# A change to a kernel

A Trainium2 kernel in raw Bass. Each change is traced through the code before it is run; then its result is given, and at the end why.

## The inputs

From the reference program:

~~~python
D_MODEL = 1024
BATCH = 1
SEQ = 128
DEPTH = 2
DEC_BATCH = 1
DEC_SEQ = 512
PAST_LEN = 128
GRID_W = 64
N_MIXERS = 2
N_DA = (DEPTH + 1) // 2
N_ML = DEPTH // 2
DA_HEADS = 8
DA_DK = 64
DA_DV = 2 * DA_DK
DA_QK = DA_HEADS * 2 * DA_DK
DA_V = DA_HEADS * DA_DV
ML_HEADS = 4
ML_DK = D_MODEL // 2 // ML_HEADS
ML_DV = D_MODEL // ML_HEADS
ML_QK = ML_HEADS * ML_DK
ML_V = ML_HEADS * ML_DV
ML_GATES = 2 * 2 * ML_HEADS
ML_IN = 2 * ML_QK + 2 * ML_V + ML_GATES
ML_CHUNK = 64
CONV_W = 3
D_FF = 2816
Q_BLOCK = 128
ROPE_THETA = 10000.0
ALPHA = (2 * DEPTH) ** 0.25
BETA = (8 * DEPTH) ** -0.25
EPS = 1e-5
kernel_name = 'hybrid_diffattn_mlstm_dit_step'
~~~

The reference program's inputs, by name, type and shape:

~~~text
x_prompt: float32 [1, 128, 1024]
x_sample: float32 [1, 512, 1024]
c: float32 [1, 1024]
cache_k: float32 [1, 1, 128, 8, 2, 64]
cache_v: float32 [1, 1, 128, 8, 128]
state_C: float32 [1, 1, 2, 4, 128, 256]
state_n: float32 [1, 1, 2, 4, 128]
state_m: float32 [1, 1, 2, 4]
c_ctx: float32 [1024]
ada_w: float32 [2, 1024, 6144]
ada_b: float32 [2, 6144]
ln_g: float32 [2, 2, 1024]
ln_b: float32 [2, 2, 1024]
da_w_qkv: float32 [1, 1024, 3072]
da_lam: float32 [1, 4, 64]
da_subln: float32 [1, 128]
da_w_o: float32 [1, 1024, 1024]
ml_w_in: float32 [1, 1024, 3088]
ml_conv_w: float32 [1, 3, 1024]
ml_conv_b: float32 [1, 1024]
ml_b_gate: float32 [1, 16]
ml_norm_w: float32 [1, 4, 256]
ml_w_out: float32 [1, 1024, 1024]
ffn_w_up: float32 [2, 1024, 5632]
ffn_conv_w: float32 [2, 3, 5632]
ffn_conv_b: float32 [2, 5632]
ffn_w_down: float32 [2, 2816, 1024]
~~~

## The kernel

This version passes the check below. Parts that the changes do not touch are left out, as marked.

~~~python
import math
from contextlib import ExitStack
import numpy as np
import concourse.bass as bass
from concourse import mybir
F32 = mybir.dt.float32
F32R = mybir.dt.float32r
ALU = mybir.AluOpType
ACT = mybir.ActivationFunctionType
AX = mybir.AxisListType
P = 128
D = 1024
KT = D // P
CTX, LAT = 128, 512
PAST = 128
C0, L0 = 1, CTX + 2
TP = 644
# ... lines 18 to 24 left out
DEPTH = 2
ALPHA = (2 * DEPTH) ** 0.25
# ... lines 27 to 30 left out
NMOD = 6 * KT
AS = KT
NA = DEPTH * NMOD // AS
BUILD = 3
# ... lines 35 to 58 left out
SPANS = ((C0, C0 + CTX, 0), (L0, L0 + LAT, 1))
def hybrid_step(nc, a, o):
    ctx = ExitStack()
    with ctx:
# ... lines 63 to 66 left out
        def sem(name):
            return ctx.enter_context(nc.semaphore(name))
        X = sb("X", [P, KT, TP])
        Hh = sb("Hh", [P, KT, TP], F32R)
        Hl = sb("Hl", [P, KT, TP], F32R)
# ... lines 72 to 80 left out
        la = sb("la", [P, KT, 2])
        lb = sb("lb", [P, KT, 2])
# ... lines 83 to 90 left out
        h32 = [h32t[:, k, :] for k in range(2)]
# ... lines 92 to 100 left out
        with ExitStack() as s:
            awr = [sb(f"awr{k}", [P, 2, 512], F32, s) for k in range(AS)]
            ahi = [sb(f"ahi{k}", [P, 2, 512], F32R, s) for k in range(AS // 2)]
            alo = [sb(f"alo{k}", [P, 2, 512], F32R, s) for k in range(AS // 2)]
# ... lines 105 to 182 left out
            mS = ps("mS", [P, 2, 512], s)
            mT = ps("mT", [P, 2, 512], s)
            mO = ps("mO", [P, 2, 512], s)
        vec_in, xin, const_in, perm_in, rope_in, ckv_in = (
            sem(n) for n in ("vec_in", "xin", "const_in", "perm_in", "rope_in", "ckv_in"))
        w_landed = [sem(f"w_landed{k}") for k in range(2)]
        w_hi, w_lo = sem("w_hi"), sem("w_lo")
        tile_done = sem("tile_done")
        pj_copied = sem("pj_copied")
# ... lines 192 to 198 stand in the diff
        h32_ready, h_hi, h_ready = sem("h32_ready"), sem("h_hi"), sem("h_ready")
        o_ready, x_ready = sem("o_ready"), sem("x_ready")
        sx_ready, mu_done, d_ready, sq_ready, ss_ready, va_done, sd_ready = (
            sem(n) for n in ("sx_ready", "mu_done", "d_ready", "sq_ready", "ss_ready", "va_done", "sd_ready"))
        conv_ready, silu_ready, prod_ready, g_hi, g_ready = (
            sem(n) for n in ("conv_ready", "silu_ready", "prod_ready", "g_hi", "g_ready"))
        out_done, y_ready = sem("out_done"), sem("y_ready")
        lam_prod, lam_exp = sem("lam_prod"), sem("lam_exp")
        sc_done, nmax_ready, exp_ready, att_ready = (sem(n) for n in ("sc_done", "nmax_ready", "exp_ready", "att_ready"))
        t_full, t_free = sem("t_full"), sem("t_free")
        at_hi = sem("at_hi")
        roped, qk_hi, qk_ready, v_hi = (sem(n) for n in ("roped", "qk_hi", "qk_ready", "v_hi"))
        kv_out = [sem("k_out"), sem("v_out")]
        ck_split, sc_part = sem("ck_split"), sem("sc_part")
        ckc_hi = sem("ckc_hi")
        o_full, o_free, osq_ready, onorm, o32_clear = (
            sem(n) for n in ("o_full", "o_free", "osq_ready", "onorm", "o32_clear"))
        (wg_in, tri_in, wgh_ready, wg_ready, ax_ready, ln_ready, lf_ready, mt_full,
         mt_free, dg_ready, ms_done, ma_ready, mk_ready, mm_ready, me_ready, mat_hi,
         mo_full, mo_free, msq_ready, mconv, msilu, mq_hi, mk_scaled, mc_hi,
         c0_in, c0_split, mv_hi, dw_ready, ws_ready, c_out, mout_done) = (
            sem(n) for n in (
# ... lines 221 to 227 left out
        def loop(eng, n, body):
            with eng.Fori(0, n) as i:
                body(i)
        @block.sync
        def _(sp):
            sp.dma_start(vec[:, :], a["vecs"]).then_inc(vec_in, 16)
            sp.dma_start(ident[:, :], a["mats"][:, 0]).then_inc(const_in, 16)
            def load(src, pair, k, width, first=False):
                if not first:
                    sp.wait_ge(w_lo, 2 * pair + k - 1)
                sp.dma_start(wraw[k][:, 0:width], src).then_inc(w_landed[k], 16)
            def load_mod():
                w = a["w_ada"]
                for u in range(AS):
                    sp.dma_start(awr[u][:, :, :].rearrange("p a n -> p (a n)"), w[u]).then_inc(aw_landed[u], 16)
# ... lines 243 to 249 stand in the diff
            def load_run(w, base, n, width, at=0):
                def body(i):
                    for k in range(2):
                        load(w[bass.ds(2 * i + k + at, 1)].rearrange("a p n -> p (a n)"), base // 2 + i, k, width)
                loop(sp, n // 2, body)
            load_mod()
            sp.dma_start(perm[:, :], a["mats"][:, 1]).then_inc(perm_in, 16)
            sp.dma_start(rope[:, :, :], a["rope"]).then_inc(rope_in, 16)
            for k in range(2):
# ... lines 259 to 268 left out
            sp.wait_ge(h_ready, 2 * KT + 1)
            sp.dma_start(wgf[:, :, :], a["w_gate"]).then_inc(wg_in, 16)
            sp.dma_start(tri[:, :, :], a["mats"][:, 2:4]).then_inc(tri_in, 16)
            sp.dma_start(mask[:, 3 * P:5 * P].rearrange("p (a b) -> p a b", a=2), a["mats"][:, 4:6]).then_inc(tri_in, 16)
# ... lines 273 to 275 left out
            sp.dma_start(o["state_n"], nst[:, :, :].rearrange("p d h -> p (d h)")).then_inc(out_done, 16)
            sp.dma_start(o["state_m"].rearrange("(a c) -> a c", a=1), mst[0:1, :, :].rearrange("p d h -> p (d h)")).then_inc(out_done, 16)
            for j in range(KT):
                sp.wait_ge(y_ready, j + 1)
                sp.dma_start(o["yT"][:, j], X[:, j, :]).then_inc(out_done, 16)
            sp.wait_ge(out_done, 16 * (KT + 2))
            for w in range(2):
                sp.wait_ge(kv_out[w], 16 * DA_HEADS)
            sp.wait_ge(c_out, 32 * ML_HEADS)
        @block.gpsimd
        def _(pool):
            nc.gpsimd.memset(ones[:, :], 1.0)
            nc.gpsimd.memset(mean_w[:, :], 1.0 / D).then_inc(ones_ready, 1)
            def split_run(base, n, width):
                def body(i):
                    for k in range(2):
                        pool.wait_ge(w_hi, base + 2 * i + k + 1)
# ... lines 293 to 304 stand in the diff
                    split_run(b + 2 * (1 - half), 2 * GH - 2 * (1 - half), D)
                    split_run(b + 2 * GH, KT, WMAX)
            def output_lo(src, h_inst):
                def body(j):
                    pool.wait_ge(h_hi, KT * h_inst + j + 1)
                    lo, x, hi = (t[:, bass.ds(j, 1), :].rearrange("p a t -> p (a t)") for t in (Hl, src, Hh))
                    nc.gpsimd.tensor_tensor(lo, x, hi.bitcast(F32), ALU.subtract).then_inc(o_ready, 1)
# ... lines 312 to 318 stand in the diff
            output_lo(O32, 1)
            split_run(U_WO + 2, KT, D)
            residual(0)
            split_ffn(U_FFN0)
            split_run(U_MLIN, 2, D)
            residual(1)
            split_run(U_MLIN + 2, 6 * ML_HEADS, D)
            output_lo(O32m, 4)
            split_run(U_MLOUT + 2, KT, D)
# ... lines 328 to 330 left out
        def _(pe):
            mm = nc.tensor.matmul
            def tile(pair, k, ks, n_k=KT, src=None, pairs=1, read=None):
                v = 2 * pair + k
                hi, lo = src or (Hh, Hl)
                out = pj[k if pairs == 2 else 0]
                if ks[0] == 0:
                    pe.wait_ge(w_lo, v + 1)
                    if read is None and (not isinstance(v, int) or v > 0):
# ... lines 340 to 356 left out
            def modulation():
                pe.wait_ge(cond_ready, 1)
                def turn_rows(n, slot):
                    pe.wait_ge(row_copied, n + 1)
                    for q in range(4):
                        at = 4 * n + q
                        if isinstance(n, int):
                            out = (pmod0 if at < 2 * KT else pmod1)[:, at, :]
                        else:
                            out = pmod1[:, bass.ds(at, 1), :].rearrange("p a b -> p (a b)")
                        last = mm(out, arow[slot][:, q * P:(q + 1) * P], pick[0:4, :], start=True, stop=True)
                    last.then_inc(row_turned, 1)
                def body(i):
                    for c in range(2):
                        n = 2 * i + c
                        if not isinstance(i, int) or i > 0:
# ... lines 373 to 379 stand in the diff
                                              start=(kp + r + part == 0), stop=(kp == KT // 2 - 1 and r + part == 2))
                            last.then_inc(aw_used, 1)
                        if not isinstance(i, int) or n > 0:
                            turn_rows(n - 1, 1 - c)
                for i in range(3):
                    body(i)
                with pe.Fori(3, NA) as i:
                    body(i)
                turn_rows(2 * NA - 1, 1)
# ... lines 389 to 399 left out
            def ffn(layer, base, h_inst):
                for half in range(2):
# ... lines 402 to 407 left out
                    if half == 0:
                        first_pair(b // 2, KT, h_ready, KT * h_inst)
# ... lines 410 to 421 left out
            modulation()
            def unit(m, c):
                return 3 * m + c // 2, c % 2
            def scores(idx, h, par, i):
                if not isinstance(idx, int) or idx > 0:
# ... lines 427 to 443 left out
            def t_wait(use):
                if not isinstance(use, int) or use > 0:
# ... lines 446 to 457 left out
            def values_ctx(h, par):
                pe.wait_ge(t_free, 3 + 9 * h + 1)
                if not isinstance(h, int) or h > 0:
# ... lines 461 to 486 left out
            def step(m, par, first=False, last=False):
# ... lines 488 to 508 left out
                if not last:
                    swap(vq, u + 3, h32[0])
# ... lines 511 to 517 left out
                if not last:
                    swap(vq + 1, u + 6, h32[1])
# ... lines 520 to 525 left out
            pe.wait_ge(h_ready, KT)
            tile(0, 0, FULL)
            pe.wait_ge(perm_in, 16)
            swap(0, 0, h32[0])
            tile(0, 1, FULL)
            swap(1, 1, h32[1])
# ... lines 532 to 551 left out
            def m_wait(use):
                if not isinstance(use, int) or use > 0:
                    pe.wait_ge(mt_free, use)
            flatT = mT[:, :, :].rearrange("p a b -> p (a b)")
            def gates():
                pe.wait_ge(wg_ready, 1)
                for i in range(5):
                    c0 = L0 + i * P if i < 4 else C0
                    for j in range(KT):
                        for n, (x, w) in enumerate(((Hh, wgh), (Hh, wgl), (Hl, wgh))):
# ... lines 562 to 581 left out
            def m_scores(h, s, i):
                pe.wait_ge(mk_ready, h + 1)
                if not isinstance(h, int) or h + s > 0:
# ... lines 585 to 604 left out
            def m_turn_k(use):
                m_wait(use)
                nc.tensor.transpose(flatT[:, 0:P], h32[1][:, C0:C0 + CTX], ident[:, :]).then_inc(mt_full, 1)
            def m_values(h, part, use):
                pe.wait_ge(mt_free, use + 1)
                if not isinstance(h, int) or h + part > 0:
# ... lines 611 to 671 left out
            pe.wait_ge(h_ready, KT * 3)
# ... lines 673 to 682 left out
        def _(act):
            fn = nc.scalar.activation
            def split(pair, k, width=D, guard=True):
# ... lines 686 to 688 left out
                nc.scalar.copy(whi[k][:, 0:width], wraw[k][:, 0:width]).then_inc(w_hi, 1)
            def evac(pair, k, dst, pairs=1):
                act.wait_ge(tile_done, 2 * pair + k + 1)
                nc.scalar.copy(dst.rearrange("p (a b) -> p a b", a=2), pj[k if pairs == 2 else 0][:, :, 0:HALF]
                               ).then_inc(pj_copied, 1)
            def h_build(inst, n32):
                for j in range(KT):
                    act.wait_ge(h32_ready, KT * n32 + j + 1)
                    nc.scalar.copy(Hh[:, j, :], h32[j % 2][:, :]).then_inc(h_hi, 1)
            def layer_norm(n):
                for c in range(2):
                    act.wait_ge(d_ready, 2 * n + c + 1)
                    fn(sq[:, :, c * HALF:(c + 1) * HALF], X[:, :, c * HALF:(c + 1) * HALF], ACT.Square).then_inc(sq_ready, 1)
                act.wait_ge(va_done, 2 * n + 2)
                fn(rs[:, :, :], st_va[:, :, 0:HALF], ACT.Sqrt, bias=EPS).then_inc(sd_ready, 1)
            def out_tiles(base, width=D, last_width=D):
# ... lines 705 to 707 left out
                loop(act, KT // 2 - 1, body)
# ... lines 709 to 711 left out
            def ffn(layer, base, last=False):
                for half in range(2):
                    b = base + half * (2 * GH + KT)
                    cnt = (2 * layer + half) * GH
                    def body(i, width=D):
                        if not isinstance(i, int) or cnt + i > 0:
# ... lines 718 to 723 left out
                        fn(fsg[:, :], fcv[0][:, :], ACT.Silu).then_inc(silu_ready, 1)
                        act.wait_ge(prod_ready, cnt + i + 1)
                        g = Gh[:, bass.ds(i, 1), :].rearrange("p a t -> p (a t)") if not isinstance(i, int) else Gh[:, i, :]
                        nc.scalar.copy(g, fpr[:, :]).then_inc(g_hi, 1)
# ... lines 728 to 731 left out
                    b += 2 * GH
                    out_tiles(b, WMAX, 0 if last and half else D)
            act.wait_ge(vec_in, 16)
            fn(cond[:, :, :].rearrange("p a b -> p (a b)"), vec[:, V_COND:V_COND + 2 * KT], ACT.Silu)
            act.drain()
            nc.scalar.copy(condr[:, :, 0:2], cond[:, :, :]).then_inc(cond_hi, 1)
            def modulation(i, build=False):
                for k in range(AS):
                    act.wait_ge(aw_landed[k], 16 * (i + 1))
# ... lines 741 to 752 stand in the diff
            split(0, 0, guard=False)
            def unit(m, c):
                return 3 * m + c // 2, c % 2
            def load_cache(h):
                if not isinstance(h, int) or h > 0:
                    act.wait_ge(ck_split, h)
                hs = bass.ds(h, 1) if not isinstance(h, int) else slice(h, h + 1)
                act.dma_start(ckv[:, 0, :], a["cache_kT"][hs].rearrange("a p n -> p (a n)")).then_inc(ckv_in, 16)
                act.dma_start(ckv[:, 1, :], a["cache_v"][hs].rearrange("a p n -> p (a n)")).then_inc(ckv_in, 16)
            def exps(idx, i):
                act.wait_ge(nmax_ready, idx + 1)
                w = CTX if i == 4 else LAT + PAST
                for m in range(2):
                    last = fn(pr[:, m, 0:w], psS[:, 640 * m:640 * m + w], ACT.Exp, bias=sm[:, 2 + m:3 + m], scale=QSCALE,
                              accum_out=sm[:, 4 + m:5 + m])
                last.then_inc(exp_ready, 1)
            def turned(use, i):
                act.wait_ge(t_full, use + 1)
                if i == 4:
                    nc.scalar.copy(Aph[:, :], psT[:, 0, 0:CTX]).then_inc(at_hi, 1)
                else:
                    nc.scalar.copy(Ah[:, :, i * P:(i + 1) * P], psT[:, :, :].rearrange("p a b -> p (a b)")[:, 0:5 * P].rearrange(
                        "p (c q) -> p c q", c=5)).then_inc(at_hi, 1)
            def copy_kv(pu, h, which, dst):
                if not isinstance(h, int) or h > 0:
# ... lines 778 to 783 left out
                hs = bass.ds(h, 1) if not isinstance(h, int) else slice(h, h + 1)
                act.dma_start(o_[hs].rearrange("a p n -> p (a n)"), dst[:, C0:C0 + CTX]).then_inc(kv_out[which], 16)
            def q_hi(n, par):
                act.wait_ge(roped, 2 * n + 1)
                nc.scalar.copy(Qh[par][:, :], h32[0][:, :]).then_inc(qk_hi, 1)
            def cache_hi(n, par):
                act.wait_ge(ckv_in, 32 * (n + 1))
                nc.scalar.copy(Kh[par][:, L0 + LAT:KW], ckv[:, 0, :])
                nc.scalar.copy(Vh[par][:, 4, :], ckv[:, 1, :]).then_inc(ckc_hi, 1)
            def k_hi(n, par):
                act.wait_ge(roped, 2 * n + 2)
                nc.scalar.copy(Kh[par][:, 0:L0 + LAT], h32[1][:, 0:L0 + LAT]).then_inc(qk_hi, 1)
            def values_hi(use, par):
                act.wait_ge(t_full, use + 1)
                t = psT[:, :, :].rearrange("p a b -> p (a b)")[:, 0:5 * P].rearrange("p (c q) -> p c q", c=5)
                nc.scalar.copy(Vh[par][:, 0:4, :], t[:, 0:4, :])
                nc.scalar.copy(Vh[par][:, 5, :], t[:, 4, :]).then_inc(v_hi, 1)
            def o_tile(h):
                return O32[:, bass.ds(h, 1), :].rearrange("p a t -> p (a t)") if not isinstance(h, int) else O32[:, h, :]
            def output_hi(src, done, tiles, per=1):
                for j in tiles:
                    act.wait_ge(done, j // per + 1)
                    nc.scalar.copy(Hh[:, j, :], src[:, j, :]).then_inc(h_hi, 1)
            def o_out(h, span, w):
                act.wait_ge(o_full, 2 * h + w + 1)
                nc.scalar.copy(o_tile(h)[:, span[0]:span[1]], psO[:, 0:span[1] - span[0]]).then_inc(o_free, 1)
            def step(m, par, last=False):
# ... lines 811 to 826 left out
                if not last:
                    act.wait_ge(qk_ready, 2 * n - 1)
                    evac(*pq[0], h32[0][:, :])
# ... lines 830 to 839 left out
                if not last:
                    q_hi(n, 1 - par)
                    copy_kv(pq[1], n, 0, h32[1])
# ... lines 843 to 854 left out
                fn(ss[:, :], o_tile(h), ACT.Square).then_inc(osq_ready, 1)
# ... lines 856 to 858 left out
                fn(rs[:, :, :], psT[:, :, 0:HALF], ACT.Sqrt, scale=1.0 / P, bias=EPS).then_inc(t_free, 1)
# ... lines 860 to 862 left out
            fn(lam[:, 2:4], lam[:, 0:2], ACT.Exp).then_inc(lam_exp, 1)
            load_cache(0)
            split(0, 1, guard=False)
            evac(0, 0, h32[0][:, :])
            split(1, 0)
            q_hi(0, 0)
            copy_kv((0, 1), 0, 0, h32[1])
# ... lines 870 to 872 left out
            copy_kv((1, 0), 0, 1, v32)
            values_hi(2, 0)
            step(0, 0)
            step(0, 1)
            with act.Fori(1, DA_HEADS // 2 - 1) as m:
                step(m, 0)
                step(m, 1)
            step(DA_HEADS // 2 - 1, 0)
            step(DA_HEADS // 2 - 1, 1, last=True)
# ... lines 882 to 891 stand in the diff
            fn(lft[:, :], lft[:, :], ACT.Exp, scale=-1.0)
            act.drain()
            fn(lft[:, :], lft[:, :], ACT.Ln, bias=1.0).then_inc(ln_ready, 1)
            def m_exps(n, i):
                act.wait_ge(mm_ready, n + 1)
                spans = [(0, P), (0, P)] if i == 4 else [(0, (i + 1) * P), (i * P, LAT)]
                for d, (c0_, c1_) in enumerate(spans):
                    fn(mW[:, d, c0_:c1_], mW[:, d, c0_:c1_], ACT.Exp, bias=msm[:, 2 + d:3 + d])
                fn(msm[:, 8:12], msm[:, 4:8], ACT.Exp).then_inc(me_ready, 1)
            def m_turned(use, i):
                act.wait_ge(mt_full, use + 1)
                t = mT[:, :, :].rearrange("p a b -> p (a b)")
                if i == 4:
                    nc.scalar.copy(mAph[:, :], t[:, 0:P]).then_inc(mat_hi, 1)
                else:
                    c = (i % 2) * P
                    nc.scalar.copy(mAh[:, :, c:c + P], t[:, 0:6 * P].rearrange("p (c q) -> p c q", c=6)).then_inc(mat_hi, 1)
            def m_out(h, part):
                act.wait_ge(mo_full, 3 * h + part + 1)
                at, w = (C0, P) if part == 0 else (L0 + (part - 1) * 2 * P, 2 * P)
                nc.scalar.copy(hO[:, :, at:at + w], mO[:, :, 0:w]).then_inc(mo_free, 1)
            def m_head(h):
# ... lines 914 to 918 left out
                if not isinstance(h, int):
# ... lines 920 to 922 left out
                if not isinstance(h, int):
                    act.wait_ge(c_out, 32 * h)
                act.dma_start(c0[:, :, :], a["state_C"][:, bass.ds(h, 1)].rearrange("p a d n -> p (a d) n")).then_inc(c0_in, 16)
                act.wait_ge(mt_full, u + 1)
                flat = mT[:, :, :].rearrange("p a b -> p (a b)")
                nc.scalar.copy(ab[:, 0, :], flat[:, 0:640]).then_inc(mt_free, 1)
                act.wait_ge(mconv, 2 * h + 1)
                fn(h32[0][:, :], h32[0][:, :], ACT.Silu).then_inc(msilu, 1)
# ... lines 931 to 935 left out
                nc.scalar.copy(ab[:, 1, :], flat[:, 0:640]).then_inc(mt_free, 1)
                nc.scalar.copy(mQh[:, :], h32[0][:, :]).then_inc(mq_hi, 1)
                act.wait_ge(mconv, 2 * h + 2)
                fn(h32[1][:, :], h32[1][:, :], ACT.Silu).then_inc(msilu, 1)
                act.wait_ge(mk_scaled, h + 1)
                nc.scalar.copy(mKh[:, 0:TP - 2], h32[1][:, 0:TP - 2])
                nc.scalar.copy(mKh[:, TP - 2 + P:TP + P], msm[:, 20:22]).then_inc(mq_hi, 1)
                m_exps(5 * h, 4)
                if not isinstance(h, int):
# ... lines 945 to 950 left out
                for w in range(2):
                    act.wait_ge(mt_full, u + 4 + w)
                    t = flat[:, 0:5 * P].rearrange("p (c q) -> p c q", c=5)
                    nc.scalar.copy(vc[:, w * P:(w + 1) * P], t[:, 4, :])
                    nc.scalar.copy(mVh[:, :, w * P:(w + 1) * P], t).then_inc(mv_hi, 1)
                act.wait_ge(c0_in, 16 * (h + 1))
                nc.scalar.copy(mCh[:, :, :], c0[:, :, :]).then_inc(mc_hi, 1)
# ... lines 958 to 961 left out
                fn(sig[:, 0, :].rearrange("p (a b) -> p a b", a=2), pj[0][:, :, 0:HALF], ACT.Sigmoid).then_inc(pj_copied, 1)
# ... lines 963 to 966 left out
                fn(msm[:, 16:18], msm[:, 14:16], ACT.Exp).then_inc(ws_ready, 1)
# ... lines 968 to 973 left out
                nc.scalar.copy(nst[:, :, bass.ds(h, 1)], mT[:, :, MDV:MDV + 1])
                nc.scalar.copy(cst[:, :, :], mT[:, :, 0:MDV]).then_inc(mt_free, 1)
                act.drain()
                for d in range(2):
                    act.dma_start(o["state_C"][bass.ds(4 * d + h, 1)].rearrange("a p n -> p (a n)"), cst[:, d, :]).then_inc(c_out, 16)
                act.wait_ge(tile_done, U_MLIN + 6 * h + 6)
                fn(sig[:, 1, :].rearrange("p (a b) -> p a b", a=2), pj[0][:, :, 0:HALF], ACT.Sigmoid).then_inc(pj_copied, 1)
                m_turned(u + 10, 3)
                m_out(h, 2)
                act.wait_ge(mt_free, u + 12)
                fn(sq2[:, :, :], hO[:, :, :], ACT.Square).then_inc(msq_ready, 1)
                act.wait_ge(mt_full, u + 13)
                fn(rs[:, :, :], mT[:, :, 0:HALF], ACT.Sqrt, scale=1.0 / MDV, bias=EPS).then_inc(mt_free, 1)
            m_head(0)
            with act.Fori(1, ML_HEADS) as h:
                m_head(h)
            split(U_MLOUT // 2, 1)
# ... lines 991 to 997 stand in the diff
        def _(dve):
            tt, ts, stt = nc.vector.tensor_tensor, nc.vector.tensor_scalar, nc.vector.scalar_tensor_tensor
            def col(i, n=1):
                return vec[:, bass.ds(i, n)] if not isinstance(i, int) else vec[:, i:i + n]
            def add_bias(pm, t0, t1):
                b = vec[:, V_ADAB + t0:V_ADAB + t1]
                tt(mods[:, t0:t1, :], pm[:, t0:t1, :], b[:, :, None].to_broadcast([P, t1 - t0, 2]), ALU.add)
                dve.drain()
            def copy_rows(n, slot):
                dve.wait_ge(aw_used, KT // 2 * (n + 1))
                if not isinstance(n, int) or n > 1:
# ... lines 1009 to 1035 stand in the diff
            def coefficients(ln, shift=None, scale=None):
                at = (2 * ln[0] + ln[1]) * KT
                g, b = vec[:, V_LNG + at:V_LNG + at + KT], vec[:, V_LNB + at:V_LNB + at + KT]
                if shift is None:
                    ts(xa[:, :], g, 1.0, None, ALU.mult)
                    ts(xb[:, :], b, 1.0, None, ALU.mult)
                    dve.drain()
                    return
                ts(xa[:, :], g, ALPHA, None, ALU.mult)
                ts(xb[:, :], b, ALPHA, None, ALU.mult)
                ts(la[:, :, :], scale, 1.0, None, ALU.add)
                dve.drain()
                tt(lb[:, :, :], la[:, :, :], b[:, :, None].to_broadcast([P, KT, 2]), ALU.mult)
                dve.drain()
                tt(lb[:, :, :], lb[:, :, :], shift, ALU.add)
                tt(la[:, :, :], la[:, :, :], g[:, :, None].to_broadcast([P, KT, 2]), ALU.mult)
# ... lines 1052 to 1056 left out
            def h_build(inst):
                for k in range(2):
                    clear_pads(h32[k])
                dve.drain()
                def lo(j):
                    dve.wait_ge(h_hi, KT * inst + j + 1)
                    tt(Hl[:, j, :], h32[j % 2][:, :], Hh[:, j, :].bitcast(F32), ALU.subtract).then_inc(h_ready, 1)
                for j in range(KT):
                    if j >= 2:
                        lo(j - 2)
                    dve.drain()
                    for t0, t1, m in SPANS:
                        last = ts(h32[j % 2][:, t0:t1], X[:, j, t0:t1], la[:, j, m:m + 1], lb[:, j, m:m + 1],
                                  ALU.mult, ALU.add)
                    last.then_inc(h32_ready, 1)
                lo(KT - 2)
                lo(KT - 1)
            def gated(base, gate, pairs_of, acc, n):
# ... lines 1075 to 1077 left out
                def body(i):
                    for k in range(2):
                        dve.wait_ge(tile_done, base + 2 * i + k + 1)
                        for bank, c0, c1, at, m in PIECES:
                            x = X[:, bass.ds(2 * i + k, 1), at:at + c1 - c0].rearrange("p a t -> p (a t)")
                            gt = mods[:, bass.ds(gate + 2 * i + k, 1), m]
                            last = stt(out=x, in0=pj[k][:, bank, c0:c1], scalar=gt, in1=x, op0=ALU.mult, op1=ALU.add)
                        last.then_inc(pj_added, 1)
                        dve.drain()
                        if acc:
                            tt(sx[:, 0:TP], sx[:, 0:TP], X[:, bass.ds(2 * i + k, 1), :].rearrange("p a t -> p (a t)"),
                               ALU.add).then_inc(sx_ready, 1)
                            dve.drain()
                loop(dve, KT // 2, body)
            def layer_norm(n):
                dve.wait_ge(mu_done, n + 1)
                for c in range(2):
                    x = X[:, :, c * HALF:(c + 1) * HALF]
                    tt(x, x, st_mu[:, c:c + 1, 0:HALF].to_broadcast([P, KT, HALF]), ALU.subtract).then_inc(d_ready, 1)
                for c in range(2):
                    dve.wait_ge(sq_ready, 2 * n + c + 1)
                    nc.vector.tensor_reduce(ss[:, c * HALF:(c + 1) * HALF], sq[:, :, c * HALF:(c + 1) * HALF].rearrange(
                        "p j t -> p t j"), AX.X, ALU.add).then_inc(ss_ready, 1)
# ... lines 1101 to 1103 left out
                for c in range(2):
                    x = X[:, :, c * HALF:(c + 1) * HALF]
                    tt(x, x, rs[:, c:c + 1, :].to_broadcast([P, KT, HALF]), ALU.mult)
                dve.drain()
            def ffn(layer, base):
# ... lines 1109 to 1112 left out
                for half in range(2):
# ... lines 1114 to 1118 left out
                    def body(i):
                        for k in range(2):
# ... lines 1121 to 1123 left out
                            ts(c[:, :], f[:, 1:TP + 1], tap[1], col(b0 + 2 * i + k), ALU.mult, ALU.add)
                            dve.drain()
                            stt(out=c[:, :], in0=f[:, 0:TP], scalar=tap[0], in1=c[:, :], op0=ALU.mult, op1=ALU.add)
                            dve.drain()
                            stt(out=c[:, :], in0=f[:, 2:TP + 2], scalar=tap[2], in1=c[:, :], op0=ALU.mult,
                                op1=ALU.add).then_inc(conv_ready, 1)
# ... lines 1130 to 1134 left out
                        gh, gl = (g[:, bass.ds(i, 1), :].rearrange("p a t -> p (a t)") for g in (Gh, Gl))
                        tt(gl, fpr[:, :], gh.bitcast(F32), ALU.subtract).then_inc(g_ready, 1)
                    loop(dve, GH, body)
# ... lines 1138 to 1140 left out
            nc.vector.memset(xa[:, :], 0.0).then_inc(pj_added, 1)
            nc.vector.memset(xb[:, :], 0.0).then_inc(pj_added, 1)
            dve.wait_ge(const_in, 16)
            tt(pick[:, :], ident[:, 0:2], ident[:, 2:4], ALU.add)
            dve.wait_ge(cond_hi, 1)
            tt(condr[:, :, 2:4], cond[:, :, :], condr[:, :, 0:2].bitcast(F32), ALU.subtract).then_inc(cond_ready, 1)
            clear_pads(h32[0])
            for i in range(BUILD):
                modulation(i)
# ... lines 1150 to 1158 stand in the diff
            copy_rows(2 * NA - 1, 1)
            dve.wait_ge(row_turned, 2 * NA)
            add_bias(pmod1, 2 * KT, DEPTH * NMOD)
            dve.wait_ge(vec_in, 16)
            lv = vec[:, V_LAM:V_LAM + 4 * DK].rearrange("p (a b) -> p a b", a=4)
            tt(lamp[:, :, :], lv[:, 0:4:2, :], lv[:, 1:4:2, :], ALU.mult)
            dve.drain()
            nc.vector.tensor_reduce(lam[:, 0:2], lamp[:, :, :], AX.X, ALU.add).then_inc(lam_prod, 1)
            ts(lam[:, 6:7], vec[:, V_SUB:V_SUB + 1], 1.0 - LAM_INIT, None, ALU.mult)
# ... lines 1168 to 1170 left out
            stt(out=lam[:, 4:5], in0=lam[:, 3:4], scalar=-LAM_INIT, in1=lam[:, 2:3], op0=ALU.add, op1=ALU.subtract)
            dve.drain()
            def nmax(idx, i):
# ... lines 1174 to 1176 left out
                nc.vector.tensor_reduce(sm[:, 0:2], s_, AX.X, ALU.max)
                dve.drain()
                ts(sm[:, 2:4], sm[:, 0:2], -QSCALE, None, ALU.mult).then_inc(nmax_ready, 1)
            def combine(idx, i):
# ... lines 1181 to 1185 left out
                ts(pr[:, 0, 0:w], pr[:, 0, 0:w], sm[:, 6:7], None, ALU.mult)
                dve.drain()
                stt(out=pr[:, 0, 0:w], in0=pr[:, 1, 0:w], scalar=sm[:, 8:9], in1=pr[:, 0, 0:w], op0=ALU.mult,
                    op1=ALU.add).then_inc(att_ready, 1)
            def turned(idx, i):
                dve.wait_ge(at_hi, idx + 1)
                if i == 4:
                    tt(Apl[:, :], psT[:, 0, 0:CTX], Aph[:, :].bitcast(F32), ALU.subtract).then_inc(t_free, 1)
                else:
                    t = psT[:, :, :].rearrange("p a b -> p (a b)")[:, 0:5 * P].rearrange("p (c q) -> p c q", c=5)
                    tt(Al[:, :, i * P:(i + 1) * P], t, Ah[:, :, i * P:(i + 1) * P].bitcast(F32), ALU.subtract).then_inc(t_free, 1)
            def rotate(use, src):
# ... lines 1198 to 1202 left out
                tt(x, x, sx[:, 0:LAT], ALU.add).then_inc(roped, 1)
                dve.drain()
            def q_lo(n, par):
                dve.wait_ge(qk_hi, 2 * n + 1)
                tt(Ql[par][:, :], h32[0][:, :], Qh[par][:, :].bitcast(F32), ALU.subtract).then_inc(qk_ready, 1)
            def k_lo(n, par):
                dve.wait_ge(ckc_hi, n + 1)
                tt(Kl[par][:, L0 + LAT:KW], ckv[:, 0, :], Kh[par][:, L0 + LAT:KW].bitcast(F32), ALU.subtract)
                tt(Vl[par][:, 4, :], ckv[:, 1, :], Vh[par][:, 4, :].bitcast(F32), ALU.subtract).then_inc(ck_split, 1)
                dve.wait_ge(qk_hi, 2 * n + 2)
                tt(Kl[par][:, 0:L0 + LAT], h32[1][:, 0:L0 + LAT], Kh[par][:, 0:L0 + LAT].bitcast(F32),
                   ALU.subtract).then_inc(qk_ready, 1)
            def values_lo(n, par):
                dve.wait_ge(v_hi, n + 1)
                t = psT[:, :, :].rearrange("p a b -> p (a b)")[:, 0:5 * P].rearrange("p (c q) -> p c q", c=5)
                tt(Vl[par][:, 0:4, :], t[:, 0:4, :], Vh[par][:, 0:4, :].bitcast(F32), ALU.subtract)
                tt(Vl[par][:, 5, :], t[:, 4, :], Vh[par][:, 5, :].bitcast(F32), ALU.subtract).then_inc(t_free, 1)
            def step(m, par, last=False):
# ... lines 1221 to 1229 left out
                if not last:
                    rotate(u + 3, h32[0])
# ... lines 1232 to 1238 left out
                if not last:
                    rotate(u + 6, h32[1])
# ... lines 1241 to 1244 left out
                ot = O32[:, bass.ds(h, 1), :].rearrange("p a t -> p (a t)") if not isinstance(h, int) else O32[:, h, :]
# ... lines 1246 to 1250 left out
            rotate(0, h32[0])
            q_lo(0, 0)
            rotate(1, h32[1])
            k_lo(0, 0)
            values_lo(0, 0)
            step(0, 0)
            step(0, 1)
            with dve.Fori(1, DA_HEADS // 2 - 1) as m:
                step(m, 0)
                step(m, 1)
# ... lines 1261 to 1266 stand in the diff
            layer_norm(0)
            h_build(2)
            ffn(0, U_FFN0)
            layer_norm(1)
            coefficients((0, 1), mod(1, 0), mod(1, 1))
            h_build(3)
            nc.vector.memset(vc[:, MDV:MDV + 2], 1.0)
            nc.vector.memset(msm[:, 22:24], 0.0)
            nc.vector.memset(mask[:, 0:3 * P], 0.0)
# ... lines 1276 to 1282 left out
            tt(wgl[:, :, :], wgf[:, :, :], wgh[:, :, :].bitcast(F32), ALU.subtract).then_inc(wg_ready, 1)
            ts(mKh[:, TP - 2:TP - 2 + P], ident[:, :], 1.0, None, ALU.mult)
            ts(mKl[:, TP - 2:TP - 2 + P], ident[:, :], 0.0, None, ALU.mult)
# ... lines 1286 to 1288 left out
            tt(gt[:, :, :], g5, bg[:, None, :].to_broadcast([P, 5, 16]), ALU.add)
# ... lines 1290 to 1297 left out
            stt(out=lf[:, :, :].rearrange("p i c -> p (i c)"), in0=xff, scalar=0.0, in1=lft[:, :], op0=ALU.min,
                op1=ALU.subtract).then_inc(lf_ready, 1)
# ... lines 1300 to 1303 left out
            for d in range(2):
                last = tt(a5[:, :, 4 * d:4 * d + 4], gv[:, :, d, 0, :], bv[:, :, 4 * d:4 * d + 4], ALU.subtract)
            last.then_inc(mt_free, 2)
            dve.drain()
            def h_cols(t, h):
                return t.rearrange("p (d h) -> p d h", d=2)[:, :, bass.ds(h, 1)].rearrange("p d a -> p (d a)")
            def m_max(n, i):
                for d in range(2):
# ... lines 1312 to 1320 left out
                    tt(mW[:, d, w[0]:w[1]], src, mk, ALU.add)
                    dve.drain()
                    nc.vector.tensor_reduce(msm[:, d:d + 1], mW[:, d, w[0]:w[1]], AX.X, ALU.max)
# ... lines 1324 to 1327 left out
                ts(msm[:, 2:4], msm[:, 0:2], -1.0, None, ALU.mult)
                tt(msm[:, 4:6], m0, msm[:, 0:2], ALU.subtract)
                dve.drain()
                tt(msm[:, 6:8], msm[:, 2:4], bh[:, i, :], ALU.subtract).then_inc(mm_ready, 1)
            def m_combine(h, s, i):
# ... lines 1333 to 1341 left out
                if i < 4:
                    tt(mdn[:, 2:4], msm[:, 8:10], mS[:, 1, P:P + 2], ALU.mult)
                    dve.drain()
                    tt(mdn[:, 0:2], mdn[:, 0:2], mdn[:, 2:4], ALU.add)
# ... lines 1346 to 1352 left out
                if i < 4:
                    tt(mdn[:, 8:10], mdn[:, 6:8], msm[:, 8:10], ALU.mult)
                    dve.drain()
                    for d in range(2):
                        ts(mA[:, (4 + d) * P:(5 + d) * P], mS[:, 1, 0:P], mdn[:, 8 + d:9 + d], None, ALU.mult)
                    if i < 3:
                        ts(mA[:, (i + 1) * P:LAT], mW[:, 1, (i + 1) * P:LAT], mdn[:, 7:8], None, ALU.mult)
                d0 = 0 if i == 4 else i * P
                ts(mA[:, 0:d0 + P], mW[:, 0, 0:d0 + P], mdn[:, 6:7], None, ALU.mult)
                dve.drain()
                stt(out=mA[:, d0:d0 + P], in0=mW[:, 1, d0:d0 + P], scalar=mdn[:, 7:8], in1=mA[:, d0:d0 + P], op0=ALU.mult,
                    op1=ALU.add).then_inc(ma_ready, 1)
                dve.drain()
            def m_turned(h, s, i):
                dve.wait_ge(mat_hi, 5 * h + s + 1)
                t = mT[:, :, :].rearrange("p a b -> p (a b)")
                if i == 4:
                    tt(mApl[:, :], t[:, 0:P], mAph[:, :].bitcast(F32), ALU.subtract).then_inc(mt_free, 1)
                else:
                    c = (i % 2) * P
                    tt(mAl[:, :, c:c + P], t[:, 0:6 * P].rearrange("p (c q) -> p c q", c=6),
                       mAh[:, :, c:c + P].bitcast(F32), ALU.subtract).then_inc(mt_free, 1)
            def m_conv(h, w):
                dve.wait_ge(pj_copied, MCOP + 6 * h + w + 1)
                c = h32[w]
                tap = [col(V_MCW + KT * t + 4 * w + h) for t in range(3)]
                ts(c[:, :], sx[:, 1:TP + 1], tap[1], col(V_MCB + 4 * w + h), ALU.mult, ALU.add)
                dve.drain()
                stt(out=c[:, :], in0=sx[:, 0:TP], scalar=tap[0], in1=c[:, :], op0=ALU.mult, op1=ALU.add)
                dve.drain()
                stt(out=c[:, :], in0=sx[:, 2:TP + 2], scalar=tap[2], in1=c[:, :], op0=ALU.mult,
                    op1=ALU.add).then_inc(mconv, 1)
            def m_head(h):
                u = 2 + 13 * h
                for d in range(2):
                    c = 4 * d
                    nc.vector.tensor_copy(ah[:, :, d:d + 1], a5[:, :, bass.ds(c + h, 1)])
                    nc.vector.tensor_copy(bh[:, :, d:d + 1], bv[:, :, bass.ds(c + h, 1)])
# ... lines 1391 to 1403 left out
                tt(mQl[:, :], h32[0][:, :], mQh[:, :].bitcast(F32), ALU.subtract)
# ... lines 1405 to 1408 left out
                ts(h32[1][:, :], h32[1][:, :], KSCALE, None, ALU.mult).then_inc(mk_scaled, 1)
                dve.drain()
                dve.wait_ge(mq_hi, 2 * h + 2)
                tt(mKl[:, TP - 2 + P:TP + P], msm[:, 20:22], mKh[:, TP - 2 + P:TP + P].bitcast(F32), ALU.subtract)
                tt(mKl[:, 0:TP - 2], h32[1][:, 0:TP - 2], mKh[:, 0:TP - 2].bitcast(F32), ALU.subtract).then_inc(mk_ready, 1)
# ... lines 1414 to 1416 left out
                nc.vector.tensor_reduce(msm[:, 12:14], ab[:, :, 4 * P:5 * P], AX.X, ALU.max)
                dve.drain()
                ts(msm[:, 12:14], msm[:, 12:14], 0.0, None, ALU.max)
                dve.drain()
                tt(msm[:, 14:16], ah[:, 4, :], msm[:, 12:14], ALU.subtract).then_inc(dw_ready, 1)
                tt(mst[:, :, bass.ds(h, 1)].rearrange("p d a -> p (d a)"), msm[:, 12:14], h_cols(bs[:, 40:48], h), ALU.add)
                for w in range(2):
                    dve.wait_ge(mv_hi, 2 * h + w + 1)
                    t = mT[:, :, :].rearrange("p a b -> p (a b)")[:, 0:5 * P].rearrange("p (c q) -> p c q", c=5)
                    tt(mVl[:, :, w * P:(w + 1) * P], t, mVh[:, :, w * P:(w + 1) * P].bitcast(F32), ALU.subtract).then_inc(mt_free, 1)
                dve.wait_ge(mc_hi, h + 1)
                tt(mCl[:, :, :], c0[:, :, :], mCh[:, :, :].bitcast(F32), ALU.subtract).then_inc(c0_split, 1)
# ... lines 1429 to 1436 left out
                for d in range(2):
                    last = ts(kw[:, d, :], mT[:, 0, 0:P], msm[:, 16 + d:17 + d], None, ALU.mult)
# ... lines 1439 to 1445 left out
                for w in range(2):
                    x = hO[:, w, :].rearrange("p (a b) -> p a b", a=2)
                    last = stt(out=x, in0=mT[:, :, 0:HALF], scalar=-1.0 / MDV, in1=x, op0=ALU.mult, op1=ALU.add)
# ... lines 1449 to 1456 left out
                for w in range(2):
                    last = tt(O32m[:, bass.ds(2 * h + w, 1), :].rearrange("p a t -> p (a t)"), hO[:, w, :], sig[:, w, :], ALU.mult)
# ... lines 1459 to 1464 left out
            coefficients((1, 0), mod(1, 3), mod(1, 4))
# ... lines 1466 to 1468 left out
            h_build(5)
# ... lines 1470 to 1472 left out
            for j in range(KT):
                ts(X[:, j, :], X[:, j, :], xa[:, j:j + 1], xb[:, j:j + 1], ALU.mult, ALU.add).then_inc(y_ready, 1)
# ... lines 1475 to 1552 left out
~~~

## The check

Each version is built for the chip and then run in the instruction-level simulator with its race detector on. The run must end, and the outputs must be finite and agree with the reference within bounds. A version can fail by a data race, a semaphore race, a deadlock, NaN or inf, wrong values, a read of memory that it has not written, or a refusal by the build. The simulator fills memory that was never written with NaN and refuses most reads of bytes that still belong to an earlier tile.

## Change 1, to the kernel above

~~~diff
--- before.py
+++ after.py
@@ -192,7 +192,8 @@
         pj_added = sem("pj_added")
         aw_landed = [sem(f"aw_landed{k}") for k in range(AS)]
         aw_hi = sem("aw_hi")
-        aw_lo = [sem("aw_lo_even"), sem("aw_lo_odd")]
+        aw_lo = sem("aw_lo")
+        coef_ready, x_scaled = sem("coef_ready"), sem("x_scaled")
         aw_used = sem("aw_used")
         row_copied, row_turned = sem("row_copied"), sem("row_turned")
         cond_hi, cond_ready, ones_ready = sem("cond_hi"), sem("cond_ready"), sem("ones_ready")
@@ -243,7 +244,7 @@
                 sp.dma_start(X[:, :, :], a["xT"]).then_inc(xin, 16)
                 def body(i):
                     for k in range(AS):
-                        sp.wait_ge(aw_lo[k % 2], AS // 2 * i + k // 2 + 1)
+                        sp.wait_ge(aw_lo, AS * i + k + 1)
                         sp.dma_start(awr[k][:, :, :].rearrange("p a n -> p (a n)"), w[bass.ds(AS * i + AS + k, 1)].rearrange(
                             "a p n -> p (a n)")).then_inc(aw_landed[k], 16)
                 loop(sp, NA - 1, body)
@@ -293,12 +294,6 @@
                         nc.gpsimd.tensor_tensor(wlo[k][:, 0:width], wraw[k][:, 0:width],
                                                 whi[k][:, 0:width].bitcast(F32), ALU.subtract).then_inc(w_lo, 1)
                 loop(pool, n // 2, body)
-            def modulation(i):
-                for k in range(0, AS, 2):
-                    pool.wait_ge(aw_hi, AS * i + k + 1)
-                    nc.gpsimd.tensor_tensor(alo[k % 4][:, :, :], awr[k][:, :, :], ahi[k % 4][:, :, :].bitcast(F32),
-                                            ALU.subtract).then_inc(aw_lo[0], 1)
-            loop(pool, NA, modulation)
             def split_ffn(base):
                 for half in range(2):
                     b = base + half * (2 * GH + KT)
@@ -312,7 +307,7 @@
                 loop(pool, KT, body)
             def residual(n):
                 for j in range(KT):
-                    pool.wait_ge(h32_ready, KT * (n + 1) + j + 1)
+                    pool.wait_ge(h32_ready, KT * n + j + 1)
                     nc.gpsimd.tensor_scalar(X[:, j, :], X[:, j, :], xa[:, j:j + 1], xb[:, j:j + 1], ALU.mult,
                                             ALU.add).then_inc(x_ready, 1)
             split_run(U_QKV, 3 * DA_HEADS + 2, D)
@@ -373,7 +368,7 @@
                             pe.wait_ge(row_copied, n - 1)
                         for kp in range(KT // 2):
                             k = KT // 2 * c + kp
-                            pe.wait_ge(aw_lo[k % 2], AS // 2 * i + k // 2 + 1)
+                            pe.wait_ge(aw_lo, AS * i + k + 1)
                             for r in range(2):
                                 for part, w in enumerate((ahi[k % 4], alo[k % 4])):
                                     last = mm(prow[c][:, :], condr[:, 2 * kp + r, :], w[:, r, :],
@@ -741,12 +736,19 @@
                     if not isinstance(i, int) or AS * i + k >= 4:
                         act.wait_ge(aw_used, AS * i + k - 3)
                     nc.scalar.copy(ahi[k % 4][:, :, :], awr[k][:, :, :]).then_inc(aw_hi, 1)
-                    if build and k == AS // 2 - 1:
-                        act.wait_ge(h32_ready, i - (BUILD - 1))
-                        nc.scalar.copy(Hh[:, bass.ds(i - BUILD, 1), :].rearrange("p a t -> p (a t)"), h32[0][:, :]
-                                       ).then_inc(h_hi, 1)
+                    if build and k == 1:
+                        x, hh = (t[:, bass.ds(i - BUILD, 1), :].rearrange("p a t -> p (a t)") for t in (X, Hh))
+                        act.wait_ge(h_ready, i - BUILD)
+                        for t0, t1, m in SPANS:
+                            fn(h32[0][:, t0:t1], x[:, t0:t1], ACT.Identity, scale=la[:, bass.ds(i - BUILD, 1), m],
+                               bias=lb[:, bass.ds(i - BUILD, 1), m])
+                        act.drain()
+                        nc.scalar.copy(hh, h32[0][:, :]).then_inc(h_hi, 1)
+                    if build and k == 4:
+                        fn(x, x, ACT.Copy, scale=ALPHA).then_inc(x_scaled, 1)
             for i in range(BUILD):
                 modulation(i)
+            act.wait_ge(coef_ready, 1)
             with act.Fori(BUILD, BUILD + KT) as i:
                 modulation(i, build=True)
             modulation(NA - 1)
@@ -882,10 +884,10 @@
             output_hi(O32, onorm, (KT - 1,))
             out_tiles(U_WO)
             layer_norm(0)
-            h_build(2, 1)
+            h_build(2, 0)
             ffn(0, U_FFN0, last=False)
             layer_norm(1)
-            h_build(3, 2)
+            h_build(3, 1)
             act.wait_ge(wg_in, 16)
             nc.scalar.copy(wgh[:, :, :], wgf[:, :, :]).then_inc(wgh_ready, 1)
             act.wait_ge(ax_ready, 1)
@@ -991,7 +993,7 @@
             output_hi(O32m, mout_done, range(KT), per=2)
             out_tiles(U_MLOUT)
             layer_norm(2)
-            h_build(5, 3)
+            h_build(5, 2)
             ffn(1, U_FFN1, last=True)
             layer_norm(3)
         @block.vector
@@ -1009,27 +1011,17 @@
                     dve.wait_ge(row_turned, n - 1)
                 nc.vector.tensor_copy(arow[slot][:, :], prow[slot][:, :]).then_inc(row_copied, 1)
             def modulation(i, build=False):
-                if build:
-                    x = X[:, bass.ds(i - BUILD, 1), :].rearrange("p a t -> p (a t)")
-                    hl, hh = (h[:, bass.ds(i - BUILD, 1), :].rearrange("p a t -> p (a t)") for h in (Hl, Hh))
-                for k in range(1, AS, 2):
+                for k in range(AS):
                     dve.wait_ge(aw_hi, AS * i + k + 1)
-                    tt(alo[k % 4][:, :, :], awr[k][:, :, :], ahi[k % 4][:, :, :].bitcast(F32), ALU.subtract).then_inc(aw_lo[1], 1)
-                    if k == 1 and build:
-                        for t0, t1, m in SPANS:
-                            last = ts(h32[0][:, t0:t1], x[:, t0:t1], la[:, bass.ds(i - BUILD, 1), m],
-                                      lb[:, bass.ds(i - BUILD, 1), m], ALU.mult, ALU.add)
-                        last.then_inc(h32_ready, 1)
-                        dve.drain()
-                    if k == 3 and (not isinstance(i, int) or i > 0):
-                        copy_rows(2 * i - 1, 1)
-                    if k == 5 and build:
-                        ts(x, x, ALPHA, None, ALU.mult)
+                    tt(alo[k % 4][:, :, :], awr[k][:, :, :], ahi[k % 4][:, :, :].bitcast(F32), ALU.subtract).then_inc(aw_lo, 1)
+                    if k == 3:
+                        if not isinstance(i, int) or i > 0:
+                            copy_rows(2 * i - 1, 1)
+                        if build:
+                            hl, hh = (h[:, bass.ds(i - BUILD, 1), :].rearrange("p a t -> p (a t)") for h in (Hl, Hh))
+                            dve.wait_ge(h_hi, i - (BUILD - 1))
+                            tt(hl, h32[0][:, :], hh.bitcast(F32), ALU.subtract).then_inc(h_ready, 1)
                 copy_rows(2 * i, 0)
-                if build:
-                    dve.wait_ge(h_hi, i - (BUILD - 1))
-                    tt(hl, h32[0][:, :], hh.bitcast(F32), ALU.subtract).then_inc(h_ready, 1)
-                    dve.drain()
             def mod(layer, which):
                 at = layer * NMOD + which * KT
                 return mods[:, at:at + KT, :]
@@ -1150,9 +1142,8 @@
             dve.wait_ge(row_turned, 2 * KT // 4)
             add_bias(pmod0, 0, 2 * KT)
             ts(la[:, :, :], mod(0, 1), 1.0, None, ALU.add)
-            ts(lb[:, :, :], mod(0, 0), 1.0, None, ALU.mult)
             dve.wait_ge(xin, 16)
-            dve.drain()
+            ts(lb[:, :, :], mod(0, 0), 1.0, None, ALU.mult).then_inc(coef_ready, 1)
             with dve.Fori(BUILD, BUILD + KT) as i:
                 modulation(i, build=True)
             modulation(NA - 1)
@@ -1261,6 +1252,7 @@
             step(DA_HEADS // 2 - 1, 0)
             step(DA_HEADS // 2 - 1, 1, last=True)
             coefficients((0, 0), mod(0, 3), mod(0, 4))
+            dve.wait_ge(x_scaled, KT)
             gated(U_WO, 2 * KT, 2, True, 0)
             for w in range(2):
                 dve.wait_ge(kv_out[w], 16 * DA_HEADS)
~~~

### Trace

**Step 1. Hunks in order.**
- Semaphores: the `aw_lo` pair becomes one; `coef_ready` and `x_scaled` are new.
- SP: reloads of `awr[k]` wait `aw_lo >= AS*i+k+1`.
- GpSimd: the `modulation` loop goes.
- GpSimd `residual`: the `h32_ready` wait drops by KT.
- PE: waits on the single `aw_lo`.
- ACT modulation: Identity `X`→`h32[0]`, drain, copy to `Hh`, scaling of `X` by ALPHA at k=4; one `coef_ready` wait before the loop.
- ACT `h_build`: the second argument is one lower in three places.
- DVE modulation: all eight `alo` subtracts; `Hl` is built at k=3; the affine and the scaling are gone.
- DVE coefficients: the drain is gone, and the `lb` write increments `coef_ready`.
- DVE before `gated(U_WO...)`: waits `x_scaled >= KT`.

**Step 2. Unit counts on `aw_lo`.** NA = 2·48/8 = 12. DVE increments once per unit, in unit order, so unit 8i+k brings the value to 8i+k+1.
- PE trip 0, k=0 waits 1; trip 5, k=4 waits 45; trip 11, k=7 waits 96. All match.
- SP's last reload has i=10, k=7 and waits 88, the end of the read of `awr[7]` in trip 10. ACT's read of that buffer precedes `aw_hi`, which DVE awaited.

There is one incrementer, so no other increment can meet these waits.

**Step 3. May DVE overwrite `alo[k%4]` while PE reads it?** DVE waits only `aw_hi >= 8i+k+1`. ACT, before that copy, ran `act.wait_ge(aw_used, AS * i + k - 3)`. For i=3, k=0 this is 21, meaning units 0 to 20 are used; slot 0's previous unit is 20. For i=3, k=1 it is 22, and unit 21 had slot 1. The order carries through `aw_hi` for the even slots DVE has taken over too.

**Step 4. Row traffic against the new DVE order.** In trip i, DVE does k=0..3, then `copy_rows(2i-1, 1)`, the build part, k=4..7, then `copy_rows(2i, 0)`.
- PE at c=0 needs `row_copied >= 2i-1`, met at the end of DVE's previous trip. It uses units 0..3, then `turn_rows(2i-1)` needs `row_copied >= 2i`, given at DVE's k=3.
- DVE's `copy_rows(2i-1)` needs `aw_used >= 8i`, all from the previous trip.
- ACT at k=4 needs `aw_used >= 8i+1`, from PE's c=0 half, whose `alo` input DVE made before any wait on the build part.

Trip 3: `copy_rows(5)` waits aw_used 24 and row_turned 4; both come from bodies 0 to 2. No cycle here.

**Step 5. Build handshake.** ACT at k=1 has already issued `aw_hi` for k=0 and 1, then waits `h_ready >= i-3`.
- i=3: the wait is 0 and passes. ACT writes `h32[0]`, drains, and copies to `Hh`, so h_hi=1. DVE at k=3 waits `h_hi >= 1` and raises h_ready to 1.
- i=4: ACT waits 1; DVE waits h_hi 2.
- i=7: ACT waits 4, DVE waits 5.
- i=10: ACT waits 7, DVE waits 8, and h_ready ends at 8.

Could DVE stall at k=3 while ACT needs it? ACT's k=1 needs DVE only up to k=3 of the trip before, and k=2 and 3 need aw_used 8i-1 and 8i, also earlier. The wait edges all point backward.

**Step 6. Hazards on `h32[0]`.** The read-after-write inside ACT is Identity then copy, with `act.drain()` between. The overwrite in the next trip races with DVE's `tt(hl, h32[0]...)` unless `h_ready` orders it; it does, exactly one trip back. The copy also reads pad columns 0, 129, 642 and 643: DVE's `clear_pads(h32[0])` precedes `coef_ready`. After trip 10, ACT's `evac(0, 0, h32[0])` waits on tile_done, and PE's tile follows `pe.wait_ge(h_ready, KT)`, so DVE's last read is finished.

**Step 7. Is everything ACT reads ready at `coef_ready`?** `add_bias` ends in a drain, so `mods` is settled for both `ts`. The increment sits on the `lb` write, and `la` was written just before by the same engine. VectorE is strict FIFO, and the Trainium skill, under "VectorE: DVE Perf Modes", describes an unheld instruction that may start early, so start order alone is weak. What is needed is completion of `la` before completion of an equal-sized later `ts`. Both are the same instruction form over 16 elements, from `mods` in SBUF to SBUF, in one in-order pipe, so `lb`'s completion trails `la`'s. `X` is covered because DVE passed `dve.wait_ge(xin, 16)` before issuing the incrementing instruction. The `row_turned >= 4` wait is met in body 2 (n=4 turns row 3), before anything needs ACT's loop.

**Step 8. Legality of the new ACT work.** `scale` and `bias` are fp32 `[P,1]` slices; "ScalarE: Activation LUTs" in the Trainium skill allows both as per-partition pointers and computes func(scale·in+bias). It lists copy and identity as filler in every table set. The dynamic index form was already used for `la` and `lb` as scalars on DVE. For k=4, `x` was bound at k=1 in the same Python call, so the name exists. Copy with `scale=ALPHA` gives ALPHA·x; its input equals its output exactly, element for element.

**Step 9. `X` ordering.** Identity reads `X[:, j]` at k=1, a drain follows, and the in-place scaling comes at k=4: no overtaking. DVE no longer touches `X` in the loop. Its first visible later access is in `gated`, behind `x_scaled >= 8`, and eight trips give 8. ACT has no wait on that DVE code. Lines 1246 to 1250 and other gaps are unseen.

**Step 10. Renumbered `h32_ready`.** The build no longer increments it. `h_build(2)` in DVE raises it 1..8, `h_build(3)` 9..16, `h_build(5)` 17..24. ACT's `h_build(2, 0)` waits j+1, `(3, 1)` waits 8+j+1, `(5, 2)` waits 16+j+1. `residual(0)` waits j+1 and `residual(1)` 8+j+1: each follows DVE's read of `X[:, j]` in the matching build. `h_hi` keeps eight from the build, so instance 1 starts at 9 as `output_lo(O32, 1)` expects.

**Step 11. Waits that left with removed code.** GpSimd now reaches `split_run(U_QKV...)` at once, but its `w_hi` wait holds it until ACT's `split(0, 0)`, after ACT's modulation. Could `wlo` overlay `awr` or `alo`? The allocation lines are left out; the older order did not hold GpSimd for PE's last `alo` reads either. On DVE, the drain after the `Hl` write is gone, and no nearby DVE instruction reads `Hl`. Later `coefficients` rewrites `la` and `lb`; DVE had waited h_hi 8, past ACT's last Identity.

**Step 12. Weighing.** No wait is unmet, no count is off, and each moved access has an ordering line. The riskiest new access is ACT's write of `h32[0]`, closed by `act.wait_ge(h_ready, i - BUILD)`; next is the read of `la` through `coef_ready`. The remaining doubt is in unseen overlays and in the builder's handling of dynamic pointer operands on ACT. The forecast is a pass.

Verdict before the run: it passes the check (chance of passing: 84 in 100).

### Result

The version passed the check. It also gave the right result on a Trainium2 chip.

## Why change 1 passed

A near version deadlocked:

~~~text
DeadlockException: Deadlock detected!
simulate(): machine quiescent with 23 timeline(s) still parked — deadlock:
  core 0 I-11318: parked on SemWait { wait: SyncWait { sync_type: semaphore, id: 109, ant_name: Some("w_lo"), wait_mode: sem_ge_reg, wait_value: None, wait_reg: Some("SP_tmp_223") }, receive_overhead_ns: 0 }
  core 0 I-3265: parked on SemWait { wait: SyncWait { sync_type: semaphore, id: 132, ant_name: Some("h_ready"), wait_mode: sem_ge_imm, wait_value: Some(9), wait_reg: None }, receive_overhead_ns: 12 }
[cut]
~~~

From that version to this one:

~~~diff
--- before.py
+++ after.py
@@ -194,5 +194,5 @@
         aw_hi = sem("aw_hi")
         aw_lo = sem("aw_lo")
-        x_scaled = sem("x_scaled")
+        coef_ready, x_scaled = sem("coef_ready"), sem("x_scaled")
         aw_used = sem("aw_used")
         row_copied, row_turned = sem("row_copied"), sem("row_turned")
@@ -308,5 +308,5 @@
             def residual(n):
                 for j in range(KT):
-                    pool.wait_ge(h32_ready, KT * (n + 1) + j + 1)
+                    pool.wait_ge(h32_ready, KT * n + j + 1)
                     nc.gpsimd.tensor_scalar(X[:, j, :], X[:, j, :], xa[:, j:j + 1], xb[:, j:j + 1], ALU.mult,
                                             ALU.add).then_inc(x_ready, 1)
@@ -749,5 +749,5 @@
             for i in range(BUILD):
                 modulation(i)
-            act.wait_ge(h32_ready, 1)
+            act.wait_ge(coef_ready, 1)
             with act.Fori(BUILD, BUILD + KT) as i:
                 modulation(i, build=True)
@@ -885,8 +885,8 @@
             out_tiles(U_WO)
             layer_norm(0)
-            h_build(2, 1)
+            h_build(2, 0)
             ffn(0, U_FFN0, last=False)
             layer_norm(1)
-            h_build(3, 2)
+            h_build(3, 1)
             act.wait_ge(wg_in, 16)
             nc.scalar.copy(wgh[:, :, :], wgf[:, :, :]).then_inc(wgh_ready, 1)
@@ -994,5 +994,5 @@
             out_tiles(U_MLOUT)
             layer_norm(2)
-            h_build(5, 3)
+            h_build(5, 2)
             ffn(1, U_FFN1, last=True)
             layer_norm(3)
@@ -1144,5 +1144,5 @@
             ts(la[:, :, :], mod(0, 1), 1.0, None, ALU.add)
             dve.wait_ge(xin, 16)
-            ts(lb[:, :, :], mod(0, 0), 1.0, None, ALU.mult).then_inc(h32_ready, 1)
+            ts(lb[:, :, :], mod(0, 0), 1.0, None, ALU.mult).then_inc(coef_ready, 1)
             with dve.Fori(BUILD, BUILD + KT) as i:
                 modulation(i, build=True)
~~~

The easiest place to break was the count on `h32_ready`. The loop that builds `Hh` no longer increments it, yet `residual` and ACT's `h_build` counted on its eight increments. This version moves each wait down by KT: `h_build(2, 0)` waits 1 to 8, `h_build(3, 1)` 9 to 16, `h_build(5, 2)` 17 to 24, and `residual(n)` waits `KT * n + j + 1`. DVE's three builds supply exactly 24. The start signal has its own semaphore, `coef_ready`.

In the near version `h32_ready` got only 1 before `h_build(2)`. DVE adds two more, then its `lo(0)` waits for `h_hi`. ACT's `h_build(2, 1)` and Pool's `residual(0)` both wait for 9, while the value is 3. So `Hh` is never copied, DVE never makes the ninth `h_ready` increment, and the message shows a wait for `h_ready` at 9, likely PE's first FFN pair. SP's park on `w_lo` is likely downstream. The deciding rule comes from the code: the threshold of a cumulative wait must be counted from the increments that remain. The message confirms the stall.

The trace in hindsight. Step 10 decided it: without the build's increments, the waits 1 to 8, 9 to 16 and 17 to 24 match DVE's. Step 5 is false in "ACT's k=1 needs DVE only up to k=3 of the trip before": `act.wait_ge(aw_used, AS * i + k - 3)` asks 8i-2, so unit 8i-3 must be used, which is k=5 of that trip. It is still earlier, so no cycle arises. Step 7's order of `lb` behind `la` is inferred there from the in-order pipe; simulator and chip passed. Steps 9 and 11 rested partly on left-out lines; the pass settles the overlay and ACT pointer-operand doubts for this kernel.

To carry over. When a change removes a producer's increments from a cumulative semaphore, recount every later wait on it on every engine, and check that a new start signal does not shift that count.
